# A change to a kernel

A Trainium2 kernel in Tile. Each change is traced through the code before it is run; then its result is given, and at the end why.

## The reference

~~~python
import jax, jax.numpy as jnp
from jax import lax
import numpy as np
D_MODEL = 1024
BATCH = 1
SEQ = 2048
DEPTH = 2
N_A_LAYERS = DEPTH // 2
N_B_LAYERS = DEPTH - N_A_LAYERS
LRU_WIDTH = D_MODEL * 3 // 2
LRU_BLOCKS = 16
LRU_BLOCK_W = LRU_WIDTH // LRU_BLOCKS
CONV_WIDTH = 4
LRU_C = 8.0
N_Q_HEADS = 16
N_KV_HEADS = 2
GROUP = N_Q_HEADS // N_KV_HEADS
HEAD_DIM = 64
ATT_WIDTH = N_Q_HEADS * HEAD_DIM
WINDOW = 128
BLOCK = 128
EPS = 1e-6
kernel_name = "yoco_rglru_swa_sink_alibi_trunk"
def rmsnorm(x, g):
    x32 = x.astype(jnp.float32)
    y = x32 * lax.rsqrt(jnp.mean(x32 * x32, axis=-1, keepdims=True) + EPS)
    return (y * g.astype(jnp.float32)).astype(x.dtype)
def causal_depthwise_conv(u, w, b):
    r = u.shape[-1]
    out = lax.conv_general_dilated(
        u, w.astype(u.dtype)[:, None, :], window_strides=(1,),
        padding=[(CONV_WIDTH - 1, 0)],
        dimension_numbers=("NWC", "WIO", "NWC"),
        feature_group_count=r)
    return out + b.astype(u.dtype)
def _linear_combine(c1, c2):
    a1, b1 = c1
    a2, b2 = c2
    return a1 * a2, a2 * b1 + b2
def rglru_layer(x, norm_g, w_in, conv_w, conv_b, wr, br, wi, bi, lam, w_out):
    bsz, seq, _ = x.shape
    h = rmsnorm(x, norm_g)
    u = h @ w_in
    xb, gate = u[..., :LRU_WIDTH], u[..., LRU_WIDTH:]
    xb = causal_depthwise_conv(xb, conv_w, conv_b)
    xs = xb.reshape(bsz, seq, LRU_BLOCKS, LRU_BLOCK_W)
    r = jax.nn.sigmoid((jnp.einsum('bshi,hij->bshj', xs, wr).reshape(bsz, seq, LRU_WIDTH) + br).astype(jnp.float32))
    i = jax.nn.sigmoid((jnp.einsum('bshi,hij->bshj', xs, wi).reshape(bsz, seq, LRU_WIDTH) + bi).astype(jnp.float32))
    log_a = -LRU_C * r * jax.nn.softplus(-lam.astype(jnp.float32))
    a = jnp.exp(log_a)
    b = jnp.sqrt(-jnp.expm1(2.0 * log_a)) * (i * xb.astype(jnp.float32))
    _, hs = lax.associative_scan(_linear_combine, (a, b), axis=1)
    y = hs.astype(x.dtype) * jax.nn.silu(gate)
    return x + y @ w_out
def sliding_window_sink_attention(q, k, v, sinks):
    bsz, seq = q.shape[0], q.shape[1]
    nb = seq // BLOCK
    qb = q.reshape(bsz, nb, BLOCK, N_KV_HEADS, GROUP, HEAD_DIM)
    def band(t):
        cur = t.reshape(bsz, nb, BLOCK, N_KV_HEADS, HEAD_DIM)
        prev = jnp.concatenate([jnp.zeros_like(cur[:, :1]), cur[:, :-1]], axis=1)
        return jnp.concatenate([prev, cur], axis=2)
    kb, vb = band(k), band(v)
    scale = HEAD_DIM ** -0.5
    s = jnp.einsum('bnqkgd,bnskd->bnkgqs', qb, kb).astype(jnp.float32) * scale
    qi = jnp.arange(BLOCK)[:, None] + BLOCK
    kj = jnp.arange(2 * BLOCK)[None, :]
    dist = qi - kj
    abs_k = jnp.arange(nb)[:, None, None] * BLOCK - BLOCK + kj[None]
    valid = (dist >= 0)[None] & (dist < WINDOW)[None] & (abs_k >= 0)
    slopes = jnp.exp2(-8.0 * jnp.arange(1, N_Q_HEADS + 1, dtype=jnp.float32) / N_Q_HEADS)
    slopes = slopes.reshape(N_KV_HEADS, GROUP)
    alibi = -slopes[:, :, None, None] * dist.astype(jnp.float32)[None, None]
    s = jnp.where(valid[None, :, None, None], s + alibi[None, None], -jnp.inf)
    sink = sinks.astype(jnp.float32).reshape(N_KV_HEADS, GROUP)[None, None, :, :, None, None]
    m = jnp.maximum(jnp.max(s, axis=-1, keepdims=True), sink)
    p = jnp.exp(s - m)
    denom = jnp.sum(p, axis=-1, keepdims=True) + jnp.exp(sink - m)
    p = (p / denom).astype(v.dtype)
    o = jnp.einsum('bnkgqs,bnskd->bnqkgd', p, vb)
    return o.reshape(bsz, seq, ATT_WIDTH)
def swa_layer(x, k, v, norm_g, w_in, q_norm_g, sinks, w_out):
    bsz, seq, _ = x.shape
    h = rmsnorm(x, norm_g)
    u = h @ w_in
    q, gate = u[..., :ATT_WIDTH], u[..., ATT_WIDTH:]
    q = rmsnorm(q.reshape(bsz, seq, N_Q_HEADS, HEAD_DIM), q_norm_g)
    o = sliding_window_sink_attention(q, k, v, sinks)
    y = o * jax.nn.silu(gate)
    return x + y @ w_out
def setup_inputs(seed: int = 0) -> dict:
    key = jax.random.key(seed)
    ks = jax.random.split(key, 20)
    nA, nB, R, D = N_A_LAYERS, N_B_LAYERS, LRU_WIDTH, D_MODEL
    f32 = jnp.float32
    nrm = lambda k, shape, s: jax.random.normal(k, shape, f32) * s
    x = jax.random.normal(ks[0], (BATCH, SEQ, D), f32)
    a_norm_g = 1.0 + nrm(ks[1], (nA, D), 0.02)
    a_w_in = nrm(ks[2], (nA, D, 2 * R), D ** -0.5)
    a_conv_w = nrm(ks[3], (nA, CONV_WIDTH, R), CONV_WIDTH ** -0.5)
    a_conv_b = nrm(ks[4], (nA, R), 0.01)
    a_gate_r_w = nrm(ks[5], (nA, LRU_BLOCKS, LRU_BLOCK_W, LRU_BLOCK_W), LRU_BLOCK_W ** -0.5)
    a_gate_r_b = nrm(ks[6], (nA, R), 0.01)
    a_gate_i_w = nrm(ks[7], (nA, LRU_BLOCKS, LRU_BLOCK_W, LRU_BLOCK_W), LRU_BLOCK_W ** -0.5)
    a_gate_i_b = nrm(ks[8], (nA, R), 0.01)
    a8 = jax.random.uniform(ks[9], (nA, R), f32, 0.9, 0.999)
    a0 = a8 ** (1.0 / LRU_C)
    a_lambda = jnp.log(a0) - jnp.log1p(-a0)
    a_w_out = nrm(ks[10], (nA, R, D), R ** -0.5)
    kv_norm_g = 1.0 + nrm(ks[11], (D,), 0.02)
    w_kv = nrm(ks[12], (D, 2 * N_KV_HEADS * HEAD_DIM), D ** -0.5)
    k_norm_g = 1.0 + nrm(ks[13], (HEAD_DIM,), 0.02)
    b_norm_g = 1.0 + nrm(ks[14], (nB, D), 0.02)
    b_w_in = nrm(ks[15], (nB, D, 2 * ATT_WIDTH), D ** -0.5)
    q_norm_g = 1.0 + nrm(ks[16], (nB, HEAD_DIM), 0.02)
    sinks = nrm(ks[17], (nB, N_Q_HEADS), 0.5)
    b_w_out = nrm(ks[18], (nB, ATT_WIDTH, D), ATT_WIDTH ** -0.5)
    return {"x": x, "a_norm_g": a_norm_g, "a_w_in": a_w_in, "a_conv_w": a_conv_w,
            "a_conv_b": a_conv_b, "a_gate_r_w": a_gate_r_w, "a_gate_r_b": a_gate_r_b,
            "a_gate_i_w": a_gate_i_w, "a_gate_i_b": a_gate_i_b, "a_lambda": a_lambda,
            "a_w_out": a_w_out, "kv_norm_g": kv_norm_g, "w_kv": w_kv, "k_norm_g": k_norm_g,
            "b_norm_g": b_norm_g, "b_w_in": b_w_in, "q_norm_g": q_norm_g, "sinks": sinks,
            "b_w_out": b_w_out}
def reference(x, a_norm_g, a_w_in, a_conv_w, a_conv_b, a_gate_r_w, a_gate_r_b,
              a_gate_i_w, a_gate_i_b, a_lambda, a_w_out, kv_norm_g, w_kv, k_norm_g,
              b_norm_g, b_w_in, q_norm_g, sinks, b_w_out):
    bsz, seq, _ = x.shape
    k = v = None
    for layer in range(DEPTH):
        if layer < N_A_LAYERS:
            l = layer
            x = rglru_layer(x, a_norm_g[l], a_w_in[l], a_conv_w[l], a_conv_b[l],
                            a_gate_r_w[l], a_gate_r_b[l], a_gate_i_w[l], a_gate_i_b[l],
                            a_lambda[l], a_w_out[l])
            if layer == N_A_LAYERS - 1:
                kv = rmsnorm(x, kv_norm_g) @ w_kv
                kv = kv.reshape(bsz, seq, 2, N_KV_HEADS, HEAD_DIM)
                k = rmsnorm(kv[:, :, 0], k_norm_g)
                v = kv[:, :, 1]
        else:
            l = layer - N_A_LAYERS
            x = swa_layer(x, k, v, b_norm_g[l], b_w_in[l], q_norm_g[l], sinks[l], b_w_out[l])
    return x
_drawn_inputs = setup_inputs
def setup_inputs(seed=0):
    import zlib
    import numpy as np
    out = dict(_drawn_inputs(seed))
    spreads = {}
    factors = {'a_norm_g': 5.232,
     'a_gate_r_b': 8.0,
     'a_gate_i_b': 8.0,
     'kv_norm_g': 8.0,
     'k_norm_g': 8.0,
     'b_norm_g': 8.0,
     'q_norm_g': 8.0,
     'sinks': 64.0}
    for name, (base, spread) in spreads.items():
        noise = np.random.default_rng([zlib.crc32(name.encode()), seed]).standard_normal(out[name].shape)
        drawn = base * np.exp(spread * noise) if base else spread * noise
        out[name] = __import__('jax').numpy.asarray(drawn.astype(out[name].dtype))
    for name, factor in factors.items():
        out[name] = (out[name] * factor).astype(out[name].dtype)
    return out
~~~

## The kernel

This version passes the check below. Parts that the changes do not touch are left out, as marked.

~~~python
import itertools
import math
from contextlib import ExitStack
import numpy as np
import concourse.bass as bass
import concourse.tile as tile
from concourse import mybir
from concourse.masks import make_identity
from concourse._compat import with_exitstack
F32 = mybir.dt.float32
F16 = mybir.dt.float16
BF16 = mybir.dt.bfloat16
I32 = mybir.dt.int32
U32 = mybir.dt.uint32
AF = mybir.ActivationFunctionType
ALU = mybir.AluOpType
AX = mybir.AxisListType
P = 128
S = 2048
D = 1024
R = 1536
NB = S // P
KD = D // P
KR = R // P
CH = 512
NCH = S // CH
NTRI = 4
HEADS = 16
HD = 64
EPS = 1e-6
GCOLS = 576
NEG = -3.0e38
GAP_QK, GAP_SOFT, GAP_PT, NORM_AT, SPLIT_AT = 700.0, 8000.0, 9500.0, 0, 5
RATE = (3, 2, 2, 2)
LN2_15 = 15.0 * math.log(2.0)
DEBUG = ()
@with_exitstack
def trunk(ctx, tc, x, wA, gw, par, gains, woA, wkv, wB, woB, vec, alib, out, dbg=None):
    nc = tc.nc
    dbg = dbg or {}
    act, dve, pool, pe = nc.scalar, nc.vector, nc.gpsimd, nc.tensor
    cp = ctx.enter_context(tc.tile_pool(name="cp", bufs=1))
    wp = ctx.enter_context(tc.tile_pool(name="wp", bufs=1))
    xpool = ExitStack()
    xp = xpool.enter_context(tc.tile_pool(name="xn", bufs=1))
    tmp = [xp]
    dr = ctx.enter_context(tc.tile_pool(name="dr", bufs=1, space=bass.MemoryType.DRAM))
    psA = ExitStack()
    tpb = [2]
    psum = [psA.enter_context(tc.tile_pool(name="psA", bufs=1, space=bass.MemoryType.PSUM))]
    id16 = xp.tile([P, P], F16, name="id16")
    make_identity(nc, id16)
    id32 = xp.tile([P, P], F32, name="id32")
    make_identity(nc, id32)
    ones = cp.tile([P, P], F32, name="ones")
    dve.memset(ones, 1.0)
    mhalf = cp.tile([P, HEADS], F32, name="mhalf")
    dve.memset(mhalf, -0.5)
    gain = xp.tile([P, 3 * KD], F32, name="gain")
    nc.sync.dma_start(gain, gains)
    gabs = xp.tile([P, 3 * KD], F32, name="gabs")
    dve.scalar_tensor_tensor(gabs, gain, -1.0, gain, ALU.mult, ALU.max)
    pr = xp.tile([P, KR, 8], F32, name="pr")
    nc.sync.dma_start(pr, par.rearrange("p (t c) -> p t c", c=8))
    yD = dr.tile([NB, P, KR, P], F32, name="yD")
    x1D = dr.tile([NB, P, D], F32, name="x1D")
    def pst(shape, dt, tag, name, bufs):
        return psum[0].tile(shape, dt, tag=tag, name=name, bufs=bufs)
    cnt = [0]
    def uniq(s):
        cnt[0] += 1
        return f"{s}_{cnt[0]}"
    def floor2(mx, n, keep):
        tp = pst([n, P], F32, "tp", uniq("f2t"), 2)
        pe.transpose(tp, mx, id32)
        m1 = xp.tile([n, 1], F32, tag="f2m", name=uniq("f2m"), bufs=2)
        dve.tensor_reduce(m1, tp, AX.X, ALU.max)
        m2 = xp.tile([n, 1], F32, tag="f2n", name=uniq("f2n"), bufs=2)
        dve.tensor_scalar(m2, m1, 1e-30, None, ALU.max)
        m3 = xp.tile([n, 1], F32, tag="f2o", name=uniq("f2o"), bufs=2)
        dve.tensor_scalar(m3.bitcast(U32), m2.bitcast(U32), 0x7F800000, None, ALU.bitwise_and)
        dg = xp.tile([n, n], F32, tag="f2d", name=uniq("f2d"), bufs=2)
# ... lines 83 to 86 left out
    def col(name, n=1):
        return tmp[0].tile([P, n], F32, tag=f"{name}{n}", name=uniq(name), bufs=2)
    def mm(o, lhsT, rhs, start, stop):
        pe.matmul(o, lhsT, rhs, start=start, stop=stop, skip_group_check=True)
    cb2 = xp.tile([P, 2], F32, name="cb2")
    cneg = xp.tile([P, KR], F32, name="cneg")
    chalf = xp.tile([P, KR], F32, name="chalf")
    def conv_bounds():
        cabs = xp.tile([P, KR, 5], F32, name="cabs")
        dve.scalar_tensor_tensor(cabs, pr[:, :, 0:5], -1.0, pr[:, :, 0:5], ALU.mult, ALU.max)
        csum = xp.tile([P, KR], F32, name="csum")
        dve.tensor_reduce(csum, cabs[:, :, 0:4], AX.X, ALU.add)
        cmx = xp.tile([P, 2], F32, name="cmx")
        dve.tensor_reduce(cmx[:, 0:1], csum, AX.X, ALU.max)
        dve.tensor_reduce(cmx[:, 1:2], cabs[:, :, 4], AX.X, ALU.max)
        floor2(cmx, 2, cb2)
    def decay():
        nlam = xp.tile([P, KR], F32, name="nlam")
        lamv = pr[:, :, 7]
        dve.tensor_scalar(nlam, lamv, -1.0, None, ALU.mult)
        nal = xp.tile([P, KR], F32, name="nal")
        dve.tensor_tensor(nal, nlam, lamv, ALU.min)
        ee = xp.tile([P, KR], F32, name="ee")
        act.activation(ee, nal, AF.Exp)
        e2 = xp.tile([P, KR], F32, name="e2")
        dve.tensor_scalar(e2, ee, 2.0, None, ALU.add)
        e3 = xp.tile([P, KR], F32, name="e3")
        dve.reciprocal(e3, e2)
        sv = xp.tile([P, KR], F32, name="sv")
        dve.tensor_tensor(sv, ee, e3, ALU.mult)
        s2 = xp.tile([P, KR], F32, name="s2")
        dve.tensor_tensor(s2, sv, sv, ALU.mult)
        hn = xp.tile([P, KR], F32, name="hn")
        dve.tensor_scalar(hn, s2, 1.0 / 17.0, 1.0 / 15.0, ALU.mult, ALU.add)
        for d in (13, 11, 9, 7, 5, 3, 1):
            dve.tensor_tensor(hn, hn, s2, ALU.mult)
            dve.tensor_scalar(hn, hn, 1.0 / d, None, ALU.add)
        dve.tensor_tensor(hn, hn, sv, ALU.mult)
        sp = xp.tile([P, KR], F32, name="sp")
        dve.tensor_scalar(sp, nlam, 0.0, None, ALU.max)
        dve.scalar_tensor_tensor(sp, hn, 2.0, sp, ALU.mult, ALU.add)
        dve.tensor_scalar(cneg, sp, -8.0, None, ALU.mult)
        dve.tensor_scalar(chalf, sp, 4.0, None, ALU.mult)
    def wtile(name):
        return wp.tile([P, 2, 3072], F16, tag="W", name=name, bufs=4)
    def absmax_rows(src, nk, gcol, dest):
        a = col("amx", nk)
        dve.tensor_reduce(a, src, AX.X, ALU.max, apply_absolute_value=True)
        dve.tensor_tensor(a, a, gabs[:, gcol : gcol + nk], ALU.mult)
        dve.tensor_reduce(dest, a, AX.X, ALU.max)
    def row_scales(nk, gcol, inv):
        gs = col("gs", nk)
        dve.tensor_scalar(gs, gain[:, gcol : gcol + nk], inv, 16384.0, ALU.mult, ALU.mult)
        return gs
    def split_flat(src, scale, hi, lo):
        act.activation(hi, src, AF.Copy, scale=scale)
        dve.scalar_tensor_tensor(lo, src, scale, hi, ALU.mult, ALU.subtract)
    def rstd10(ss):
        var = col("var")
        dve.tensor_scalar(var, ss, 1.0 / D, EPS, ALU.mult, ALU.add)
        rs = col("rs")
        pool.tensor_tensor(rs, var, mhalf[:, 0:1], ALU.pow)
        r10 = col("r10")
        dve.tensor_scalar(r10, rs, 1024.0, None, ALU.mult)
        return r10
    def normalize(xb, hi, lo):
        ss = col("ss")
        act.activation(lo.bitcast(BF16), xb, AF.Square, accum_out=ss)
        split_flat(xb, rstd10(ss), hi, lo)
    def transpose_to(parts, dest):
        for w in range(2):
            tp = pst([P, KD, P], F16, "tp", uniq("xt"), tpb[0])
            for k in range(KD):
                pe.transpose(tp[:, k], parts[w][:, k * P : (k + 1) * P], id16)
            if w == 0:
                act.copy(dest[:, w], tp)
            else:
                dve.tensor_copy(dest[:, w], tp)
    def flip(src, dest):
        nc.sync.dma_start_transpose(dest, src)
    def run_side(side, n):
        for _ in range(n):
            if next(side, None) is None:
                return
    def drain(g):
        for _ in g or ():
            pass
    PASSES = ((0, 0), (0, 1), (1, 0))
    p1pool = ExitStack()
    p1 = p1pool.enter_context(tc.tile_pool(name="p1", bufs=1, side="right"))
    ymx = xp.tile([P, NCH, KR], F32, name="ymx")
    xnT = [xp.tile([P, 2 * KD * CH], F16, name=f"xnT{c}") for c in range(NCH)]
    xnV = [t.rearrange("p (w k n) -> p w k n", w=2, k=KD) for t in xnT]
    uhist = xp.tile([P, KR, 3], F32, name="uhist")
    hlast = xp.tile([P, KR], F32, name="hlast")
    def stx(name, shape, dt=F32):
        return p1.tile(shape, dt, tag="st", name=uniq(name), bufs=3)
    def load_x(c, b, dst):
        nc.sync.dma_start(dst, x[c * CH + b * P : c * CH + (b + 1) * P, :])
    def turn_x(c, b, parts):
        transpose_to(parts, xnV[c][:, :, :, b * P : (b + 1) * P])
    def xparts(i):
        if i % 2 == 0:
            t = p1.tile([P, 2, D], F16, tag="xhl", name=uniq("xhl"), bufs=1)
            return t[:, 0], t[:, 1]
        return tuple(p1.tile([P, D], F16, tag=f"ri{w}", name=uniq("xri"), bufs=4) for w in range(2))
    def norm_chunk(c):
        for b in range(CH // P):
            xb = stx("xb", [P, D])
            load_x(c, b, xb)
            yield 1
            t = p1.tile([P, 2, D], F16, tag="xhl", name=uniq("xhl"), bufs=1)
            normalize(xb, t[:, 0], t[:, 1])
            flip(t.rearrange("p w d -> p (w d)"), xnV[c].rearrange("p w k n -> p (w k) n")[:, :, b * P : (b + 1) * P])
            yield 1
    def prep_part(g, part, W):
        st = []
        for h in range(2):
            t = stx("st", [P, 4, 384])
            c0 = part * R + g * 384
            nc.sync.dma_start(
                t, wA[:, c0 : c0 + 384].rearrange("(k p) c -> p k c", p=P)[:, 4 * h : 4 * h + 4]
            )
            st.append(t)
        yield 1
        mx = col("mx", 2)
        for h in range(2):
            absmax_rows(st[h], 4, 4 * h, mx[:, h : h + 1])
            yield 1
        m = col("m")
        dve.tensor_reduce(m, mx, AX.X, ALU.max)
        pw = col("pw%d" % part)
        floor2(m, 1, pw)
        inv = col("inv")
        dve.reciprocal(inv, pw)
        gs = row_scales(KD, 0, inv)
        w = wtile(uniq("w")).rearrange("p a (k c) -> p a k c", k=KD)
        W["w%d" % part], W["p%d" % part] = w, pw
        for k in range(KD):
            split_flat(st[k // 4][:, k % 4], gs[:, k : k + 1], w[:, 0, k], w[:, 1, k])
            if k % 2:
                yield 1
    def prep_gates(g, W):
        st = stx("gst", [P, 2 * GCOLS])
        nc.sync.dma_start(st, gw[g])
        yield 1
        m = col("m")
        dve.tensor_reduce(m, st, AX.X, ALU.max, apply_absolute_value=True)
        yield 1
        pw = col("pwg")
        floor2(m, 1, pw)
        inv = col("inv")
        dve.reciprocal(inv, pw)
        sc = col("gsc")
        dve.tensor_scalar(sc, inv, 16384.0, None, ALU.mult)
        w = p1.tile([P, 2, 2, GCOLS], F16, tag="gw", name=uniq("gw"), bufs=2)
        for i in range(2):
            split_flat(st[:, i * GCOLS : (i + 1) * GCOLS], sc, w[:, 0, i], w[:, 1, i])
            yield 1
        W["gt"], W["pg"] = w, pw
    def scales_x(g, W):
        px = W["p0"]
        b1 = col("b1")
        dve.tensor_scalar(b1, px, cb2[:, 0:1], 4096.0, ALU.mult, ALU.mult)
        b2 = col("b2")
        dve.scalar_tensor_tensor(b2, cb2[:, 1:2], 2.0, b1, ALU.mult, ALU.add)
        pb = col("pb")
        dve.tensor_scalar(pb.bitcast(U32), b2.bitcast(U32), 0x7F800000, None, ALU.bitwise_and)
        ipb = col("ipb")
        dve.reciprocal(ipb, pb)
        cws = col("cws")
        dve.tensor_scalar(cws, ipb, px, 1.0 / 1024.0, ALU.mult, ALU.mult)
        cbs = col("cbs")
        dve.tensor_scalar(cbs, ipb, 16384.0, None, ALU.mult)
        cw = xp.tile([P, 3, 5], F32, tag="cwS", name=uniq("cwS"), bufs=2)
        dve.tensor_scalar(cw[:, :, 0:4], pr[:, 3 * g : 3 * g + 3, 0:4], cws, None, ALU.mult)
        dve.tensor_scalar(cw[:, :, 4:5], pr[:, 3 * g : 3 * g + 3, 4:5], cbs, None, ALU.mult)
        isig = col("isig")
        dve.tensor_scalar(isig, pb, 2.0**-14, None, ALU.mult)
        W["cw"], W["isig"], W["pb"] = cw, isig, pb
    def scales_g(W):
        rsc = col("rsc")
        dve.tensor_scalar(rsc, W["pb"], W["pg"], 2.0**-28, ALU.mult, ALU.mult)
        gsc = col("gsc2")
        dve.tensor_scalar(gsc, W["p1"], 2.0**-24, None, ALU.mult)
        W["rsc"], W["gsc"] = rsc, gsc
    def prep(g, W):
        yield from prep_part(g, 0, W)
        scales_x(g, W)
        yield from prep_part(g, 1, W)
        yield from prep_gates(g, W)
        scales_g(W)
    def proj(w, j, c, name):
        o = pst([P, CH], F32, "mm", name, 6)
        n = 0
        for wi, xi in PASSES:
            for k in range(KD):
                mm(o, w[:, wi, k, j * P : (j + 1) * P], xnV[c][:, xi, k, :], n == 0, n == 3 * KD - 1)
                n += 1
        return o
    def unit(g, c, W, last=False):
        xs, hls, gss = [], [], []
        def inx(j):
            t = 3 * g + j
            o = proj(W["w0"], j, c, uniq("pu"))
            u = p1.tile([P, CH + 3], F32, tag="u", name=uniq("u"), bufs=3)
            act.copy(u[:, 3:], o)
            if c == 0:
                pool.memset(u[:, 0:3], 0.0)
            else:
                pool.tensor_copy(u[:, 0:3], uhist[:, t])
            if c + 1 < NCH:
                pool.tensor_copy(uhist[:, t], u[:, CH : CH + 3])
            xc = p1.tile([P, CH], F32, tag="xc", name=uniq("xc"), bufs=4)
            cw = W["cw"]
            dve.tensor_scalar(xc, u[:, 0:CH], cw[:, j, 0:1], cw[:, j, 4:5], ALU.mult, ALU.add)
            for d in range(1, 4):
                dve.scalar_tensor_tensor(xc, u[:, d : d + CH], cw[:, j, d : d + 1], xc, ALU.mult, ALU.add)
            hl = p1.tile([P, 2, CH], F16, tag="hl", name=uniq("hl"), bufs=4)
            act.copy(hl[:, 0], xc)
            dve.tensor_tensor(hl[:, 1], xc, hl[:, 0], ALU.subtract)
            xs.append(xc)
            hls.append(hl)
        def ing(j):
            o = proj(W["w1"], j, c, uniq("pg"))
            gs = p1.tile([P, CH], F32, tag="gs", name=uniq("gs"), bufs=4)
            act.activation(gs, o, AF.Sigmoid, scale=W["gsc"])
            dve.scalar_tensor_tensor(gs, o, W["gsc"], gs, ALU.mult, ALU.mult)
            gss.append(gs)
        def gate(w):
            gt = W["gt"]
            o = [pst([P, CH], F32, "mm", uniq("pr"), 6) for _ in range(3)]
            for j in range(3):
                for n, (wi, xi) in enumerate(PASSES):
                    mm(o[j], gt[:, wi, w, j * P : (j + 1) * P], hls[j][:, xi], n == 0, False)
            for n, (wi, xi) in enumerate(PASSES):
                mm(o[0][96:128], gt[:, wi, w, 384:416], hls[1][:, xi], False, n == 2)
                mm(o[1][0:64], gt[:, wi, w, 416:480], hls[0][:, xi], False, n == 2)
            for n, (wi, xi) in enumerate(PASSES):
                mm(o[1][64:128], gt[:, wi, w, 480:544], hls[2][:, xi], False, n == 2)
                mm(o[2][0:32], gt[:, wi, w, 544:576], hls[1][:, xi], False, n == 2)
            row = []
            for j in range(3):
                t = 3 * g + j
                v = p1.tile([P, CH], F32, tag=f"ri{w}", name=uniq("ri"), bufs=4)
                act.activation(v, o[j], AF.Sigmoid, bias=pr[:, t, 5 + w : 6 + w], scale=W["rsc"])
                row.append(v)
            return row
        def decayed(ra):
            qs = []
            for j in range(3):
                t = 3 * g + j
                q = p1.tile([P, CH], F32, tag="q", name=uniq("q"), bufs=3)
# ... lines 340 to 347 left out
        def recur(j, a, i, q):
            t = 3 * g + j
            dve.scalar_tensor_tensor(i, xs[j], W["isig"], i, ALU.mult, ALU.mult)
            dve.scalar_tensor_tensor(q, a, 1.0, q, ALU.add, ALU.mult)
            dve.tensor_tensor(i, i, q, ALU.mult)
            h = p1.tile([P, CH], F32, tag="h", name=uniq("h"), bufs=2)
            init = 0.0 if c == 0 else hlast[:, t : t + 1]
            dve.tensor_tensor_scan(h, a, i, init, ALU.mult, ALU.add)
            if c + 1 < NCH:
                pool.tensor_copy(hlast[:, t : t + 1], h[:, CH - 1 : CH])
            return h
        def emit_y(j, h):
            t = 3 * g + j
            gs = gss[j]
            dve.tensor_tensor(gs, h, gs, ALU.mult)
            dve.tensor_reduce(ymx[:, c, t : t + 1], gs, AX.X, ALU.max, apply_absolute_value=True)
            pool.dma_start(
                yD[4 * c : 4 * c + 4, :, t, :].rearrange("b p n -> p b n"),
                gs.rearrange("p (b n) -> p b n", n=P),
            )
# ... lines 368 to 394 left out
    xb0 = [xs2[b // 3][:, (b % 3) * D : (b % 3 + 1) * D] for b in range(6)]
# ... lines 396 to 401 left out
    for b in range(4):
        parts[b] = xparts(b)
        normalize(xb0[b], *parts[b])
        if b > 0:
            turn_x(0, b - 1, parts[b - 1])
        if b < 2:
            next(part0)
        if b == 1:
            next(part0)
    turn_x(0, 3, parts[3])
    drain(part0)
    conv_bounds()
    scales_x(0, W0)
    def first_side():
        yield from prep_part(0, 1, W0)
        yield from prep_gates(0, W0)
        decay()
        scales_g(W0)
    def side0():
        for c in range(1, NCH):
            yield from norm_chunk(c)
            yield "chunk"
    def w_out_scale():
        omx = xp.tile([P, KR], F32, name="omx")
        for k in range(KR):
            st = stx("wst", [P, D])
            nc.sync.dma_start(st, woA[k * P : (k + 1) * P, :])
            yield 1
            dve.tensor_reduce(omx[:, k : k + 1], st, AX.X, ALU.max, apply_absolute_value=True)
        om = col("m")
        dve.tensor_reduce(om, omx, AX.X, ALU.max)
        yield 1
        floor2(om, 1, pwo)
        iwo = xp.tile([P, 1], F32, name="iwo")
        dve.reciprocal(iwo, pwo)
        dve.tensor_scalar(swo, iwo, 16384.0, None, ALU.mult)
    wo = []
    def w_out_prep(q):
        w = wtile(uniq("wo")).rearrange("p a (k c) -> p a k c", k=3)
        wo.append(w)
        for k in range(3):
            st = stx("wst", [P, D])
            nc.sync.dma_start(st, woA[(3 * q + k) * P : (3 * q + k + 1) * P, :])
            yield 1
            split_flat(st, swo, w[:, 0, k], w[:, 1, k])
    def y_scale(c):
        ym = col("m")
        dve.tensor_reduce(ym, ymx[:, c], AX.X, ALU.max)
        floor2(ym, 1, py[c])
        iy = col("iy")
        dve.reciprocal(iy, py[c])
        dve.tensor_scalar(sy[c], iy, 16384.0, None, ALU.mult)
        dve.tensor_scalar(cA[c], py[c], pwo, 2.0**-28, ALU.mult, ALU.mult)
    pwo = xp.tile([P, 1], F32, name="pwo")
    swo = xp.tile([P, 1], F32, name="swo")
    py, sy, cA = ([xp.tile([P, 1], F32, name=f"{n}{c}") for c in range(NCH)] for n in ("py", "sy", "cA"))
    W = W0
    for g in range(NTRI):
        Wn = {}
        if g == 0:
            side = itertools.chain(first_side(), side0())
        elif g + 1 < NTRI:
            side = prep(g + 1, Wn)
        else:
            side = itertools.chain(w_out_scale(), w_out_prep(0), w_out_prep(1))
        for c in range(NCH):
            last = g == NTRI - 1 and c == NCH - 1
            if last:
                drain(side)
                side = w_out_prep(2)
            if g == 0 and c == NCH - 1:
                side = prep(1, Wn)
            for _ in unit(g, c, W, last):
                run_side(side, RATE[g] if not (g == 0 and c == 0) else 5)
            if g == 0 and c + 1 < NCH:
                while next(side, "chunk") != "chunk":
                    pass
            if g == NTRI - 1 and not last and c > 0:
                y_scale(c - 1)
        drain(side)
        W = Wn
    y_scale(NCH - 2)
    drain(w_out_prep(3))
    y_scale(NCH - 1)
    p1pool.close()
    bw = ctx.enter_context(tc.tile_pool(name="bw", bufs=1, side="right", reuse_waits="tile"))
    wq = [bw.tile([P, 2, 2, 2 * D], F16, name=f"wq{i}") for i in range(4)]
    wk = bw.tile([P, 2, KD, 256], F16, name="wk")
    vecs = bw.tile([P, 144], F32, name="vecs")
    xT = [bw.tile([P, 2 * KD, P], F16, name=f"xT{i}") for i in range(2)]
    nc.sync.dma_start(vecs, vec)
    pB = {k: bw.tile([P, 1], F32, name=f"pw_{k}") for k in ("kv", "q", "g", "o")}
    swb = bw.tile([P, 1], F32, name="swb")
    def out_block(b):
        c = b // 4
        base = xnT[b % 3].bitcast(F32)
        yb = base[:, 0 : KR * P]
        nc.sync.dma_start(yb, yD[b].rearrange("p t n -> p (t n)"))
        xb = base[:, KR * P : KR * P + D]
        nc.sync.dma_start(xb, x[b * P : (b + 1) * P, :])
        h0 = 2 * (KR * P + D)
        yh = [xnT[b % 3][:, h0 + i * KR * P : h0 + (i + 1) * KR * P] for i in range(2)]
        split_flat(yb, sy[c], *yh)
        o = [pst([P, CH], F32, "mm", uniq("po"), 6) for _ in range(2)]
        for lo, hi in ((0, 9), (9, KR)):
            for n in range(2):
                i = 0
                for t in range(lo, hi):
                    for yi, wi in PASSES:
                        mm(
                            o[n],
                            yh[yi][:, t * P : (t + 1) * P],
                            wo[t // 3][:, wi, t % 3, n * CH : (n + 1) * CH],
                            t == 0 and yi == 0 and wi == 0,
                            t == KR - 1 and wi == 1,
                        )
                yield 1
        for n in range(2):
            xs_ = xb[:, n * CH : (n + 1) * CH]
            dve.scalar_tensor_tensor(xs_, o[n], cA[c], xs_, ALU.mult, ALU.add)
        pool.dma_start(x1D[b], xb)
    stg = [0]
    def bstage(n):
        stg[0] += 1
        return xnT[3].bitcast(F32)[:, (stg[0] % 2) * 2048 : (stg[0] % 2) * 2048 + n]
# ... lines 527 to 547 left out
    def load_kv(i):
        st = bstage(KD * 256).rearrange("p (k c) -> p k c", k=KD)
        nc.sync.dma_start(st, wkv.rearrange("(k p) c -> p k c", p=P))
        return st, wk[:, 0], wk[:, 1]
    def load_wB(half):
        def f(i):
            st = bstage(2 * D).rearrange("p (k c) -> p k c", k=2)
            nc.sync.dma_start(
                st, wB[2 * i * P : (2 * i + 2) * P, half * D : (half + 1) * D].rearrange("(k p) c -> p k c", p=P)
            )
            v = wq[i][:, :, :, half * D : (half + 1) * D]
            return st, v[:, 0], v[:, 1]
        return f
    def w_outB_scale():
# ... lines 562 to 576 left out
        dve.tensor_scalar(swb, iwb, 16384.0, None, ALU.mult)
    side = itertools.chain(
        prep_rows(load_kv, 1, KD, KD, "kv"),
        prep_rows(load_wB(0), 4, 2, 2 * KD, "q"),
# ... lines 581 to 583 left out
    for b in range(NB):
        for _ in out_block(b):
            run_side(side, 2 if b else 0)
        if b == NB - 3:
            drain(side)
            fx = xnT[3].bitcast(F32)[:, 0:D]
            nc.sync.dma_start(fx, x1D[0])
            fh = xnT[3][:, 2 * D : 4 * D]
            normalize(fx, fh[:, 0:D], fh[:, D : 2 * D])
            flip(fh, xT[0])
    xpool.close()
    psA.close()
    psum[0] = ctx.enter_context(tc.tile_pool(name="psB", bufs=1, space=bass.MemoryType.PSUM, reuse_waits="tile"))
    p3 = ctx.enter_context(tc.tile_pool(name="p3", bufs=1, reuse_waits="tile"))
# ... lines 598 to 601 left out
    xhl = ppx[:, 0 : 2 * D]
    pT = ppx[:, 2 * D : 4 * D].rearrange("p (w h n) -> p w h n", w=2, h=8)
    pU = ppx[:, 4 * D : 6 * D].rearrange("p (w h n) -> p w h n", w=2, h=8)
    def orow(wi, k):
        i = 3 * wi + k % 3 if k < 6 else 2 * wi + k - 6
        return wob[k // 3][:, i * D : (i + 1) * D]
    def prep_out(k):
        stw = p3.tile([P, D], F32, tag="f4", name=uniq("wst"), bufs=2)
        nc.sync.dma_start(stw, woB[k * P : (k + 1) * P, :])
        split_flat(stw, swb, orow(0, k), orow(1, k))
    gg = p3.tile([P, HD], F32, name="gg")
    dve.scalar_tensor_tensor(gg, vecs[:, 0:64], 0.125, vecs[:, 64:128], ALU.mult, ALU.mult)
    ggm = p3.tile([P, 1], F32, name="ggm")
    dve.tensor_reduce(ggm, gg, AX.X, ALU.max, apply_absolute_value=True)
    dve.tensor_scalar(ggm, ggm, 2.0**-20, None, ALU.max)
    pgg = p3.tile([P, 1], F32, name="pgg")
    dve.tensor_scalar(pgg.bitcast(U32), ggm.bitcast(U32), 0x7F800000, None, ALU.bitwise_and)
    igg = p3.tile([P, 1], F32, name="igg")
    dve.reciprocal(igg, pgg)
    gk = p3.tile([P, HD], F32, name="gk")
    dve.tensor_scalar(gk, gg, igg, 2048.0, ALU.mult, ALU.mult)
    qsc = p3.tile([P, HEADS], F32, name="qsc")
    ssc = p3.tile([P, HEADS], F32, name="ssc")
# ... lines 625 to 628 left out
    iss = p3.tile([P, 1], F32, name="iss")
    dve.tensor_scalar(iss, igg, 2.0**15, None, ALU.mult)
    al = p3.tile([P, 2 * P], F32, name="al")
    nc.sync.dma_start(al, alib)
    dve.tensor_scalar(al, al, iss, None, ALU.mult)
    negt = p3.tile([P, P], F32, name="negt")
    pool.affine_select(negt, ones, [[1, P]], ALU.is_gt, 0.0, base=0, channel_multiplier=-1)
    mask = p3.tile([P, P], I32, name="mask")
    dve.tensor_copy(mask, negt)
    dve.tensor_scalar(negt, negt, NEG, None, ALU.mult)
    def eps_of(key, name):
        i = p3.tile([P, 1], F32, name=name + "i")
        dve.reciprocal(i, pB[key])
        e = p3.tile([P, 1], F32, name=name)
        dve.tensor_scalar(i, i, 2.0**24, None, ALU.mult)
        dve.tensor_tensor(e, i, i, ALU.mult)
        dve.tensor_scalar(e, e, EPS, None, ALU.mult)
        return e
    epsk = eps_of("kv", "epsk")
    epsq = eps_of("q", "epsq")
    gscB = p3.tile([P, 1], F32, name="gscB")
    dve.tensor_scalar(gscB, pB["g"], 2.0**-24, None, ALU.mult)
    cB = p3.tile([P, 1], F32, name="cB")
    dve.tensor_scalar(cB, pB["o"], pB["kv"], 2.0**-31, ALU.mult, ALU.mult)
    st = [dict() for _ in range(NB)]
    def proj3(o, xt, w, n0, n1):
        i = 0
        for xi, wi in PASSES:
            for k in range(KD):
                mm(o, xt[:, xi * KD + k, :], w(wi, k)[:, n0:n1], i == 0, i == 3 * KD - 1)
                i += 1
                if i % 4 == 0:
                    yield 4 * (n1 - n0) / 2.4
    def qrow(wi, k):
        return wq[k // 2][:, wi, k % 2, :]
    def kvrow(wi, k):
        return wk[:, wi, k, :]
    def fetch(b):
        xb = p3.tile([P, D], F32, tag="x1", name=uniq("x1"), bufs=4)
        nc.sync.dma_start(xb, x1D[b])
        st[b]["x1"] = xb
    def norm(b):
        normalize(st[b]["x1"], xhl[:, 0:D], xhl[:, D : 2 * D])
        flip(xhl, xT[b % 2])
    def project(b):
# ... lines 674 to 677 left out
        kn = p3.tile([P, 2, HD], F32, tag="kn", name=uniq("kn"), bufs=1)
# ... lines 679 to 685 left out
        kd = p3.tile([P, 2, 2, 2, HD], F16, tag="kd", name=uniq("kd"), bufs=1)
# ... lines 687 to 692 left out
        kt = p3.tile([P, 2, 2, 2, P], F16, tag="kT", name=uniq("kT"), bufs=2)
# ... lines 694 to 701 left out
        v32 = p3.tile([P, 2, HD], F32, tag="v32", name=uniq("v32"), bufs=2)
        act.activation(v32, kv[:, 128:256].rearrange("p (h d) -> p h d", h=2), AF.Copy, scale=2.0**-21)
        vt = p3.tile([P, 2, 2, 2, HD], F16, tag="vt", name=uniq("vt"), bufs=2)
        act.copy(vt[:, 0, :, 0], v32)
        pool.tensor_tensor(vt[:, 0, :, 1], v32, vt[:, 0, :, 0], ALU.subtract)
        vd = p3.tile([P, 2, HD], F32, tag="vd", name=uniq("vd"), bufs=1)
# ... lines 708 to 714 left out
        qn = p3.tile([P, HEADS, HD], F32, tag="f4", name=uniq("qn"), bufs=2)
        qh = p3.tile([P, HEADS, 2, HD], F16, tag="qh", name=uniq("qh"), bufs=1)
# ... lines 717 to 724 left out
        dve.tensor_reduce(qss, sq.rearrange("p (h d) -> p h d", d=HD), AX.X, ALU.add)
        qva = col("qva", HEADS)
        dve.tensor_scalar(qva, qss, 1.0 / HD, epsq, ALU.mult, ALU.add)
        rq = col("rq", HEADS)
        pool.tensor_tensor(rq, qva, mhalf, ALU.pow)
        rq2 = col("rq2", HEADS)
        pool.tensor_tensor(rq2, rq, qsc, ALU.mult)
        pool.tensor_tensor(qn, qn, rq2.unsqueeze(2).to_broadcast([P, HEADS, HD]), ALU.mult)
        d["qn"], d["qh"] = qn, qh
    def split_q(b):
        d = st[b]
        qn, qh = d["qn"], d["qh"]
        act.copy(qh[:, :, 0], qn)
        dve.tensor_tensor(qh[:, :, 1], qn, qh[:, :, 0], ALU.subtract)
        qT = p3.tile([P, HEADS, P], F16, tag="qT", name=uniq("qT"), bufs=1)
        flip(qh.rearrange("p h r d -> p (h r d)"), qT)
        d["qT"] = qT
    def project_gate(b):
        d = st[b]
        xt = xT[b % 2]
        gs = p3.tile([P, D], F32, tag="gs", name=uniq("gs"), bufs=2)
        for n in range(2):
            o = pst([P, CH], F32, "mm", uniq("pg"), 3)
            yield from proj3(o, xt, qrow, D + n * CH, D + n * CH + CH)
            sl = gs[:, n * CH : n * CH + CH]
            act.activation(sl, o, AF.Sigmoid, scale=gscB)
            dve.scalar_tensor_tensor(sl, o, gscB, sl, ALU.mult, ALU.mult)
        d["gs"] = gs
    def attend(b):
        d = st[b]
        qT, kt, vt = d["qT"], d["kT"], d["vt"]
        s = p3.tile([P, HEADS, P], F32, tag="s", name=uniq("s"), bufs=1)
        rl = col("rl", HEADS)
        lsum = col("lsum", HEADS)
        mr = col("mr", HEADS)
# ... lines 760 to 762 left out
        def soft(n):
            hs = slice(8 * n, 8 * n + 8)
            dve.tensor_tensor(mt[:, hs], mr[:, hs], ssc[:, hs], ALU.mult)
            dve.tensor_tensor(mt[:, hs], mt[:, hs], vecs[:, 128 + 8 * n : 136 + 8 * n], ALU.max)
            dve.tensor_scalar(bi[:, hs], mt[:, hs], -1.0, LN2_15, ALU.mult, ALU.add)
            for h in range(8 * n, 8 * n + 8):
                dve.tensor_scalar(s[:, h], s[:, h], ssc[:, h : h + 1], bi[:, h : h + 1], ALU.mult, ALU.add)
            act.activation(s[:, hs], s[:, hs], AF.Exp)
            dve.tensor_tensor(sk[:, hs], vecs[:, 128 + 8 * n : 136 + 8 * n], bi[:, hs], ALU.add)
            act.activation(sk[:, hs], sk[:, hs], AF.Exp)
        def norms(n):
            hs = slice(8 * n, 8 * n + 8)
            dve.tensor_reduce(lsum[:, hs], s[:, hs], AX.X, ALU.add)
            dve.tensor_tensor(lsum[:, hs], lsum[:, hs], sk[:, hs], ALU.add)
            dve.reciprocal(rl[:, hs], lsum[:, hs])
        def scale_gate(n):
            hs = slice(8 * n, 8 * n + 8)
            gv = d["gs"].rearrange("p (h d) -> p h d", d=HD)
            pool.tensor_tensor(gv[:, hs], gv[:, hs], rl[:, hs].unsqueeze(2).to_broadcast([P, 8, HD]), ALU.mult)
        def cut(n):
            hs = slice(8 * n, 8 * n + 8)
            ph = p3.tile([P, 2, 8, P], F16, tag="ph", name=uniq("ph"), bufs=2)
            dve.tensor_copy(ph[:, 0], s[:, hs])
            dve.tensor_tensor(ph[:, 1], s[:, hs], ph[:, 0], ALU.subtract)
            return ph
        def turn(n, ph):
            flip(ph.rearrange("p w h n -> p (w h n)"), pT.rearrange("p w h n -> p (w h) n"))
            for w in range(2):
                pool.affine_select(
                    pU[:, w], pT[:, w], [[0, 8], [-1, P]], ALU.is_gt, 0.0, base=0, channel_multiplier=1
                )
        def weigh(n, y):
            for q4 in range(2):
                o = pst([P, 4, 2, HD], F32, "po", uniq("po"), 2)
                for i in range(4):
                    h = 4 * q4 + i
                    of = o[:, i].rearrange("p a d -> p (a d)")
                    mm(of, pT[:, 0, h], vt[:, 0, n].rearrange("p a d -> p (a d)"), True, False)
                    mm(of, pU[:, 0, h], vt[:, 1, n].rearrange("p a d -> p (a d)"), False, False)
                    mm(o[:, i, 0], pT[:, 1, h], vt[:, 0, n, 0], False, False)
                    mm(o[:, i, 0], pU[:, 1, h], vt[:, 1, n, 0], False, True)
                c0 = n * CH + q4 * 256
                yv = y[:, c0 : c0 + 256].rearrange("p (h d) -> p h d", d=HD)
                act.copy(yv, o[:, :, 1])
                dve.tensor_tensor(yv, yv, o[:, :, 0], ALU.add)
                if q4 == 0:
                    yield 800
        for hp in range(8):
            o = pst([P, 2, 2 * P], F32, "s", uniq("s"), 3)
            for i in range(2):
                h = 2 * hp + i
                for w in range(2):
                    mm(o[:, i], qT[:, h], kt[:, h // 8, w].rearrange("p r n -> p (r n)"), w == 0, w == 1)
            sl = s[:, 2 * hp : 2 * hp + 2]
            act.copy(sl, o[:, :, P:])
            dve.copy_predicated(sl, mask.unsqueeze(1).to_broadcast([P, 2, P]), o[:, :, 0:P])
            if b == 0:
                dve.tensor_tensor(sl, sl, negt.unsqueeze(1).to_broadcast([P, 2, P]), ALU.add)
            for i in range(2):
                h = 2 * hp + i
                dve.tensor_tensor_reduce(
                    s[:, h], s[:, h], al[:, i * P : (i + 1) * P], 1.0, -3.4e38, ALU.add, ALU.max, mr[:, h : h + 1]
                )
            yield GAP_QK
            if hp == 3:
                soft(0)
# ... lines 829 to 832 left out
        norms(1)
        yield GAP_SOFT
        scale_gate(0)
        y = p3.tile([P, D], F32, tag="f4", name=uniq("y"), bufs=2)
        yield from weigh(0, y)
        turn(1, c1)
        scale_gate(1)
# ... lines 840 to 855 left out
        yT = p3.tile([P, 2 * KD, P], F16, tag="yT", name=uniq("yT"), bufs=1)
        flip(yhl, yT)
        d["yT"] = yT
    def finish(b):
        d = st[b]
        yT = d["yT"]
        for n in range(2):
            o = pst([P, CH], F32, "mm", uniq("pf"), 3)
            yield from proj3(o, yT, orow, n * CH, n * CH + CH)
            sl = d["x1"][:, n * CH : n * CH + CH]
            dve.scalar_tensor_tensor(sl, o, d["co"], sl, ALU.mult, ALU.add)
        pool.dma_start(out[b * P : (b + 1) * P, :], d["x1"])
# ... lines 868 to 888 left out
    def weave(main, fill):
        debt = 0.0
        for gap in main:
            debt += gap
            while fill is not None and debt > 0:
                t = next(fill, None)
                if t is None:
                    fill = None
                else:
                    debt -= t
        drain(fill)
# ... lines 900 to 908 left out
    for b in range(NB):
        weave(attend(b), between(b))
    drain(finish(NB - 1))
_OUTS = [((S, D), "float32")]
def _layout(inputs):
    f = lambda n: np.ascontiguousarray(np.asarray(inputs[n]), dtype=np.float32)
    wr, wi = f("a_gate_r_w")[0], f("a_gate_i_w")[0]
    gw = np.zeros((NTRI, P, 2, GCOLS), np.float32)
    for g in range(NTRI):
        for i, w in enumerate((wr, wi)):
            b = w[4 * g : 4 * g + 4]
            o = gw[g, :, i]
            o[0:96, 0:96] = b[0]
            o[96:128, 96:128] = b[1][0:32, 0:32]
            o[0:64, 128:192] = b[1][32:96, 32:96]
            o[64:128, 192:256] = b[2][0:64, 0:64]
            o[0:32, 256:288] = b[2][64:96, 64:96]
            o[32:128, 288:384] = b[3]
            o[0:64, 384:416] = b[1][32:96, 0:32]
            o[96:128, 416:480] = b[1][0:32, 32:96]
            o[0:32, 480:544] = b[2][64:96, 0:64]
            o[64:128, 544:576] = b[2][0:64, 64:96]
    par = np.zeros((P, KR, 8), np.float32)
    par[:, :, 0:4] = f("a_conv_w")[0].reshape(4, KR, P).transpose(2, 1, 0)
    for c, n in ((4, "a_conv_b"), (5, "a_gate_r_b"), (6, "a_gate_i_b"), (7, "a_lambda")):
        par[:, :, c] = f(n)[0].reshape(KR, P).T
    gains = np.concatenate(
        [g.reshape(KD, P).T for g in (f("a_norm_g")[0], f("kv_norm_g"), f("b_norm_g")[0])], axis=1
    )
    vec = np.broadcast_to(
        np.concatenate([f("q_norm_g")[0], f("k_norm_g"), f("sinks")[0]])[None, :], (P, 144)
    )
    slopes = np.exp2(-8.0 * np.arange(1, HEADS + 1, dtype=np.float32) / HEADS).astype(np.float32)
    q, j = np.arange(P)[:, None], np.arange(P)[None, :]
    dist = np.where(j <= q, q - j, q - j + P).astype(np.float32)
    alib = -slopes[None, :2, None] * dist[:, None, :]
    return {
        "x": f("x")[0],
        "wA": f("a_w_in")[0],
        "gw": gw.reshape(NTRI, P, 2 * GCOLS),
        "par": par.reshape(P, KR * 8),
        "gains": gains,
        "woA": f("a_w_out")[0],
# ... lines 952 to 954 left out
        "vec": vec,
        "alib": alib.reshape(P, 2 * P).astype(np.float32),
    }
def kernel(**inputs):
    import concourse.bacc as _bacc
    from concourse.bass_utils import run_bass_kernel_spmd as _run
    nc = _bacc.Bacc("TRN2", target_bir_lowering=False, num_devices=1)
    arrays, args = {}, []
    for name, a in _layout(inputs).items():
        a = np.ascontiguousarray(a)
        arrays[f"in_{name}_dram"] = a
        args.append(
            nc.dram_tensor(f"in_{name}_dram", a.shape, mybir.dt.from_np(a.dtype), kind="ExternalInput").ap()
        )
    for i, (shape, dtype) in enumerate(_OUTS):
        dt = mybir.dt.from_np(np.dtype(dtype))
        args.append(nc.dram_tensor(f"out_{i}_dram", shape, dt, kind="ExternalOutput").ap())
# ... lines 972 to 976 left out
~~~

## The check

Each version is built for the chip and then run in the instruction-level simulator with its race detector on. The run must end, and the outputs must be finite and agree with the reference within bounds. A version can fail by a data race, a semaphore race, a deadlock, NaN or inf, wrong values, a read of memory that it has not written, or a refusal by the build. The simulator fills memory that was never written with NaN and refuses most reads of bytes that still belong to an earlier tile. Tile gives a tile its slot at its first write; tiles of one tag take their slots in the order in which the code first writes them, while other ready work may be reordered; a deadlock over slots is found when the kernel is built.

## Change 1, to the kernel above

~~~diff
--- before.py
+++ after.py
@@ -28,9 +28,9 @@
 HEADS = 16
 HD = 64
 EPS = 1e-6
-GCOLS = 576
+GCOLS = 480
 NEG = -3.0e38
-GAP_QK, GAP_SOFT, GAP_PT, NORM_AT, SPLIT_AT = 700.0, 8000.0, 9500.0, 0, 5
+GAP_QK, GAP_SOFT, GAP_PT, NORM_AT, SPLIT_AT = 1400.0, 8000.0, 9500.0, 0, 5
 RATE = (3, 2, 2, 2)
 LN2_15 = 15.0 * math.log(2.0)
 DEBUG = ()
@@ -286,6 +286,7 @@
         return o
     def unit(g, c, W, last=False):
         xs, hls, gss = [], [], []
+        b3 = p1.tile([P, 2, CH], F16, tag="b3", name=uniq("b3"), bufs=2)
         def inx(j):
             t = 3 * g + j
             o = proj(W["w0"], j, c, uniq("pu"))
@@ -305,6 +306,8 @@
             hl = p1.tile([P, 2, CH], F16, tag="hl", name=uniq("hl"), bufs=4)
             act.copy(hl[:, 0], xc)
             dve.tensor_tensor(hl[:, 1], xc, hl[:, 0], ALU.subtract)
+            r = slice(32 * j, 32 * j + 32)
+            nc.sync.dma_start(b3[r], hl[r])
             xs.append(xc)
             hls.append(hl)
         def ing(j):
@@ -320,11 +323,9 @@
                 for n, (wi, xi) in enumerate(PASSES):
                     mm(o[j], gt[:, wi, w, j * P : (j + 1) * P], hls[j][:, xi], n == 0, False)
             for n, (wi, xi) in enumerate(PASSES):
-                mm(o[0][96:128], gt[:, wi, w, 384:416], hls[1][:, xi], False, n == 2)
-                mm(o[1][0:64], gt[:, wi, w, 416:480], hls[0][:, xi], False, n == 2)
-            for n, (wi, xi) in enumerate(PASSES):
-                mm(o[1][64:128], gt[:, wi, w, 480:544], hls[2][:, xi], False, n == 2)
-                mm(o[2][0:32], gt[:, wi, w, 544:576], hls[1][:, xi], False, n == 2)
+                for j in range(3):
+                    r = slice(32 * j, 32 * j + 32)
+                    mm(o[j][r], gt[0:96, wi, w, 384 + 32 * j : 416 + 32 * j], b3[0:96, xi], False, n == 2)
             row = []
             for j in range(3):
                 t = 3 * g + j
@@ -734,8 +735,10 @@
     def split_q(b):
         d = st[b]
         qn, qh = d["qn"], d["qh"]
-        act.copy(qh[:, :, 0], qn)
-        dve.tensor_tensor(qh[:, :, 1], qn, qh[:, :, 0], ALU.subtract)
+        qv = qh.rearrange("p (a b) r d -> p a (b r) d", b=2)
+        q2 = qn.rearrange("p (a b) d -> p a b d", b=2)
+        act.copy(qv[:, :, 0:4:3], q2)
+        dve.tensor_tensor(qv[:, :, 1:3], q2, qv[:, :, 0:4:3], ALU.subtract)
         qT = p3.tile([P, HEADS, P], F16, tag="qT", name=uniq("qT"), bufs=1)
         flip(qh.rearrange("p h r d -> p (h r d)"), qT)
         d["qT"] = qT
@@ -807,24 +810,29 @@
                 dve.tensor_tensor(yv, yv, o[:, :, 0], ALU.add)
                 if q4 == 0:
                     yield 800
-        for hp in range(8):
-            o = pst([P, 2, 2 * P], F32, "s", uniq("s"), 3)
+        for h0 in range(0, HEADS, 4):
+            o = [pst([P, 2, 2 * P], F32, "s", uniq("s"), 3) for _ in range(2)]
+            for a in range(2):
+                for i in range(2):
+                    kh = kt[:, h0 // 8, 0].rearrange("p r n -> p (r n)")
+                    mm(o[a][:, i], qT[:, h0 + 2 * i + a], kh, True, False)
             for i in range(2):
-                h = 2 * hp + i
-                for w in range(2):
-                    mm(o[:, i], qT[:, h], kt[:, h // 8, w].rearrange("p r n -> p (r n)"), w == 0, w == 1)
-            sl = s[:, 2 * hp : 2 * hp + 2]
-            act.copy(sl, o[:, :, P:])
-            dve.copy_predicated(sl, mask.unsqueeze(1).to_broadcast([P, 2, P]), o[:, :, 0:P])
-            if b == 0:
-                dve.tensor_tensor(sl, sl, negt.unsqueeze(1).to_broadcast([P, 2, P]), ALU.add)
-            for i in range(2):
-                h = 2 * hp + i
-                dve.tensor_tensor_reduce(
-                    s[:, h], s[:, h], al[:, i * P : (i + 1) * P], 1.0, -3.4e38, ALU.add, ALU.max, mr[:, h : h + 1]
-                )
+                for a in range(2):
+                    r = slice(64 * a, 64 * a + 64)
+                    kl = kt[r, h0 // 8, 1].rearrange("p r n -> p (r n)")
+                    mm(o[a][:, i], qT[r, h0 + 2 * i + a], kl, False, True)
+            for a in range(2):
+                sl = s[:, h0 + a : h0 + 4 : 2]
+                act.copy(sl, o[a][:, :, P:])
+                dve.copy_predicated(sl, mask.unsqueeze(1).to_broadcast([P, 2, P]), o[a][:, :, 0:P])
+                if b == 0:
+                    dve.tensor_tensor(sl, sl, negt.unsqueeze(1).to_broadcast([P, 2, P]), ALU.add)
+                for h in (h0 + a, h0 + a + 2):
+                    dve.tensor_tensor_reduce(
+                        s[:, h], s[:, h], al[:, a * P : (a + 1) * P], 1.0, -3.4e38, ALU.add, ALU.max, mr[:, h : h + 1]
+                    )
             yield GAP_QK
-            if hp == 3:
+            if h0 == 4:
                 soft(0)
                 turn(0, cut(0))
                 norms(0)
@@ -918,20 +926,21 @@
         for i, w in enumerate((wr, wi)):
             b = w[4 * g : 4 * g + 4]
             o = gw[g, :, i]
-            o[0:96, 0:96] = b[0]
-            o[96:128, 96:128] = b[1][0:32, 0:32]
-            o[0:64, 128:192] = b[1][32:96, 32:96]
-            o[64:128, 192:256] = b[2][0:64, 0:64]
-            o[0:32, 256:288] = b[2][64:96, 64:96]
-            o[32:128, 288:384] = b[3]
-            o[0:64, 384:416] = b[1][32:96, 0:32]
-            o[96:128, 416:480] = b[1][0:32, 32:96]
-            o[0:32, 480:544] = b[2][64:96, 0:64]
-            o[64:128, 544:576] = b[2][0:64, 64:96]
+            for j in range(3):
+                m = [r for r in range(P) if r // 32 != j]
+                o[np.ix_(m, [j * P + r for r in m])] = b[j]
+            o[0:96, 384:480] = b[3]
+    perm = []
+    for g in range(NTRI):
+        for j in range(3):
+            m = iter(range(96 * (4 * g + j), 96 * (4 * g + j + 1)))
+            for r in range(P):
+                perm.append(96 * (4 * g + 3) + r if r // 32 == j else next(m))
+    perm = np.array(perm)
     par = np.zeros((P, KR, 8), np.float32)
-    par[:, :, 0:4] = f("a_conv_w")[0].reshape(4, KR, P).transpose(2, 1, 0)
+    par[:, :, 0:4] = f("a_conv_w")[0][:, perm].reshape(4, KR, P).transpose(2, 1, 0)
     for c, n in ((4, "a_conv_b"), (5, "a_gate_r_b"), (6, "a_gate_i_b"), (7, "a_lambda")):
-        par[:, :, c] = f(n)[0].reshape(KR, P).T
+        par[:, :, c] = f(n)[0].reshape(R)[perm].reshape(KR, P).T
     gains = np.concatenate(
         [g.reshape(KD, P).T for g in (f("a_norm_g")[0], f("kv_norm_g"), f("b_norm_g")[0])], axis=1
     )
@@ -944,11 +953,11 @@
     alib = -slopes[None, :2, None] * dist[:, None, :]
     return {
         "x": f("x")[0],
-        "wA": f("a_w_in")[0],
+        "wA": f("a_w_in")[0][:, np.concatenate([perm, R + perm])],
         "gw": gw.reshape(NTRI, P, 2 * GCOLS),
         "par": par.reshape(P, KR * 8),
         "gains": gains,
-        "woA": f("a_w_out")[0],
+        "woA": f("a_w_out")[0][perm],
         "wkv": f("w_kv"),
         "wB": f("b_w_in")[0],
         "woB": f("b_w_out")[0],
~~~

### Trace

1. Hunks in order.
 - `GCOLS` goes from 576 to 480. `GAP_QK` goes from 700 to 1400.
 - `unit` gains tile `b3` [P,2,CH] F16, tag "b3", bufs=2, in pool p1.
 - `inx` adds `nc.sync.dma_start(b3[r], hl[r])` for r = 32j..32j+31.
 - `gate` replaces four cross-tile matmuls per pass with three of K=96, M=32 from `gt[0:96]` and `b3[0:96]` into `o[j][r]`.
 - `split_q` writes hi and lo of q through strided views `qv` and `q2`.
 - `attend` handles four heads per trip with two PSUM tiles `o[0]`, `o[1]` of tag "s" (3 bufs). It issues all `kh` matmuls first, then K=64 `kl` matmuls.
 - `_layout` builds the packed gate weights anew and permutes `a_conv_w`, the biases, lambda, `wA` and `woA`.

2. Permutation. For g=0, j=0: r=0..31 gets 96*3+r, the channels of block 3, and r=32..127 gets block 0 in order. For j=1, r=32..63 gets block 3 channels 32..63. For j=2, r=64..95 gets block 3 channels 64..95. Every block's 96 channels are used once, so `perm` is a permutation of 1536. `wA` takes it on both halves, `par` on all eight columns, and `woA` on its rows. y is written by t and partition, so `h @ woA[perm]` sums the same terms. This part is consistent.

3. Gate weights. `m` has 96 entries, and `o[np.ix_(m, [j*P+r ...])] = b[j]` leaves rows and columns 32j..32j+31 zero. Columns 384..479, rows 0..95, hold b[3], and 384+96 = 480 = GCOLS. Row r of `b3` is hl row r of tile j=r//32, which is block 3 channel r. Output `o[j][32j:32j+32]` needs columns 32j..32j+31 of b[3], which is slice 384+32j:416+32j. For j=2 that is 448:480, in bounds.

4. Could the small gate matmuls overwrite instead of add? Each o[j] is one bank of its own (512 fp32). The first main matmul, `n == 0`, covers all 128 partitions and 512 columns, and all later ones have start False. Bits are set in quadrant j, so the K=96 product adds. Start partitions 0, 32, 64 are quadrant starts. No clear comes in between.

5. Who writes `b3` before it is read? Three DMAs fill partitions 0..31, 32..63, 64..95, each after both halves of its hl are written. Rows 96..127 are never written, and the only reads are `b3[0:96, xi]`. The DMA is plain F16 from SBUF to SBUF on the sync queue, with the same partitions on both sides. Tile puts the waits on it. Two slots serve consecutive units, and a slot's readers are the gates of an earlier unit. No hole shows in the printed lines.

6. Space in phase 1, in bytes per partition.
 - p1: st 18432, xhl 4096, ri0 and ri1 16384, gw 7680, u 6240, xc 8192, hl 8192, gs 8192, q 6144, h 4096, b3 4096 = 91744.
 - W slots 49152 and xnT 65536 bring it to 206432.
 - Printed small tiles in cp and xp, each rounded to 32 B, come to about 4352. About 23 `col` tags at 64 B add 1472.
 - Sum: about 212256, against about 208 KiB.

 The growth is 4096 − 1536 = 2560. The printed tiles fit with about 700 B left. Tiles in unseen lines (`decayed`, `w_outB_scale`, `prep_rows`) could matter, so this stays a small open risk.

7. `split_q`. In `qv` the merged axis (b r) runs 0 = (even, r0), 1 = (even, r1), 2 = (odd, r0), 3 = (odd, r1). `0:4:3` picks 0 and 3 and receives hi; `1:3` receives lo. After the flip, an even head has hi on partitions 0..63 and lo on 64..127, and an odd head the reverse. Shapes are [P,8,2,64] on both sides. The `kl` matmul takes r = 64a with head h0+2i+a, whose parity is a, so it picks hi rows in both cases. It also needs k-lo on both halves of `kt[..., 1]`; the lines of `project` that fill `kd` are left out, so nothing is claimed there.

8. Scores, trip h0=0. `o[a]` is [P,2,256] fp32 = 2048 B, exactly one bank, with i=0 in columns 0..255 and i=1 in columns 256..511. Issue order for a=0:
 - `mm(o[0][:, 0], qT[:, 0], kh, True, False)`: clears the bank's bits, writes columns 0..255 and sets their bits.
 - `mm(o[0][:, 1], qT[:, 2], kh, True, False)`: start is True again, in the same bank.

 What does the second start do to columns 0..255? The Trainium skill (PSUM) states that a `first_mm` matmul clears the written bits over the whole 2 KiB bank in the quadrants it writes, whichever bytes it writes, while the data stays. After it, the bits are clear on columns 0..255 and set on 256..511.

9. Then comes `mm(o[0][:, 0], qT[0:64, 0], kl, False, True)`. The bits on columns 0..255 are clear, so the product q_hi·k_lo overwrites q·k_hi instead of adding to it. For i=1, `mm(o[0][:, 1], qT[0:64, 2], kl, False, True)` finds set bits and adds properly. The a=1 bank repeats this: head 1 is lost and head 3 is right.

10. The removed loop ran w=0 and w=1 for one i before the next i's start. A clear there hit only a finished sum, which keeps its data. The new order opens both groups of a bank before either closes. `skip_group_check=True` in `mm` takes the group check off, so no refusal follows. Matmuls run in program order on the one engine, so no schedule that keeps the written order of these accesses restores the sum.

11. Middle trip h0=4: heads 4 and 5 are lost. Last trip h0=12: heads 12 and 13 are lost. In all, 8 of 16 heads in each of 16 blocks keep only the correction term, smaller than the score by roughly the F16 rounding. Their weights then follow ALiBi and the sinks with almost no q·k. With `q_norm_g` and `k_norm_g` eight times larger, the true scores are large, so the attention output changes grossly. It stays finite: the rows are full and the max is still subtracted.

12. Remaining of `attend`. `sl = s[:, h0+a : h0+4 : 2]` gives heads h0+a and h0+a+2, which match i=0,1. `al` is indexed by parity a, as h%2 was. `soft(0)` at h0 == 4 comes after heads 0..7. Four trips at 1400 equal eight at 700. Tag "s" has three slots with two used per trip; each frees after its copy and predicated copy, which depend on nothing later. The K=64 row tiles for a=0 and a=1 write different banks.

13. Weighing. The double start in one bank is certain on every run and yields finite, wrong scores. The tight space and the unseen `kd` fill are only possible troubles. The gate rework holds up. The forecast is a build that goes through, a run that ends, and outputs beyond the bounds.

Verdict before the run: it gives wrong values (chance of passing: 4 in 100).

### Result

The version gave wrong values.

~~~text
output 0 (1, 2048, 1024): relative error 6.294e-01 (under 2e-2 is asked for); farthest at (0, 985, 315): 40.73826217651367 for -121.11404418945312
~~~

## Trying a fix

Steps 8 to 10 found it. The message's output 0, relative error 6.294e-01, is the attention output after the second `True` in each `o[a]` bank. A repair must close `i` before the next start; reordering restores that and keeps the two `kl` row tiles adjacent.

~~~diff
--- before.py
+++ after.py
@@ -813,9 +813,8 @@
         for h0 in range(0, HEADS, 4):
             o = [pst([P, 2, 2 * P], F32, "s", uniq("s"), 3) for _ in range(2)]
-            for a in range(2):
-                for i in range(2):
+            for i in range(2):
+                for a in range(2):
                     kh = kt[:, h0 // 8, 0].rearrange("p r n -> p (r n)")
                     mm(o[a][:, i], qT[:, h0 + 2 * i + a], kh, True, False)
-            for i in range(2):
                 for a in range(2):
                     r = slice(64 * a, 64 * a + 64)
~~~

Each bank now sees start and finish for `i` = 0, then start and finish for `i` = 1, so the second clear meets a finished sum whose data stays. Tiles, slots, first-write order and space are unchanged. What remains is whether the left-out `kd` lines put k-lo on partitions 64..127, and whether the 1.0-scale gate rework hid an error below the large one. The old order passed for full K, so success is likely. Chance of passing: 88 in 100.

The patched version passed the check.

The run confirms that outputs come within bounds with both K=64 `kl` matmuls and the packed gates kept; it was not run on a chip. The patch cures the fault and gives up only issuing all four `kh` first. In the forecast, "1.0-scale gate rework" is wrong: those matmuls carry no 1.0. The try also calls output 0 the attention output; it is the kernel's final `out`, of which the attention is only one part. Nor must a repair close `i` = 0 before `i` = 1 begins: with start False on the `i` = 1 `kh` matmul, the one start in each bank leaves the bits of columns 256..511 clear, so that matmul overwrites them and clears nothing. That form was not run. `gate` and `weigh` show no second start inside an open sum. No hunk was tested alone, and `kd` stays unseen.

## Why change 1 failed

The deciding rule is in the Trainium skill (PSUM): `first_mm` clears the written bits over the 2 KiB bank in the written quadrants and leaves the data, measured on trn2. Before the change, `w == 0, w == 1` inside each `i` finished one sum before the next start. By that rule a chip would also compute wrong scores, without an error; not run there.

The trace in hindsight. The forecast of wrong values was right, and steps 8 to 10 decided it. Recounted: 2 × 256 × 4 = 2048 B; two lost heads in each of four trips is 8 of 16; the space sum is 206432 + 4352 + 1472 = 212256 against about 208 KiB.

Step 6 left unseen tiles open; the build and the runs reaching an output settle that space sufficed. The patched version keeps the `b3` packing, the permutation and the strided q split, so its pass agrees with steps 2 to 5 and 7 taken together. Step 7 left the fill of `kd` open. The pass shows that what those lines put there is good enough for the bounds, but since the `kl` term is a small correction, it does not prove the fill exact.

To carry over. When matmuls of several accumulation groups are regrouped, list starts and continuations per bank and quadrant in issue order. No second start may fall between another group's start and its last matmul there, even when the groups use disjoint columns.
